# A change to a kernel

A Trainium2 kernel in raw Bass. Each change is traced through the code before it is run; then its result is given, and at the end why.

## The inputs

From the reference program:

~~~python
D_MODEL = 1024
BATCH = 1
SEQ = 512
DEPTH = 2
GRID_W = 64
CTX_LEN = 256
HEAD_DIM = 64
FOURIER_GROUPS = 4
FOURIER_GROUP_DIM = 64
FOURIER_WIDTH = FOURIER_GROUPS * FOURIER_GROUP_DIM
RET_HEADS = 4
RET_DK = 64
RET_DV = 64
RET_QK_WIDTH = RET_HEADS * RET_DK
RET_WIDTH = RET_HEADS * RET_DV
RET_CHUNK = 128
ATT_HEADS = 8
ATT_KV_HEADS = 2
ATT_GROUP = ATT_HEADS // ATT_KV_HEADS
ATT_WIDTH = ATT_HEADS * HEAD_DIM
ATT_KV_WIDTH = ATT_KV_HEADS * HEAD_DIM
WINDOW = 128
ATT_BLOCK = 128
KEY_SPAN = ATT_BLOCK + 2 * WINDOW
D_MIX = FOURIER_WIDTH + RET_WIDTH + ATT_WIDTH
D_FF = 2816
N_MOD = 9
ROPE_BASE = 10000.0
ROPE_AXIS_PAIRS = HEAD_DIM // 4
NORM_EPS = 1e-6
NEG_INF = -1e30
IN_SIZES = (FOURIER_WIDTH, RET_QK_WIDTH, RET_QK_WIDTH, RET_WIDTH, RET_WIDTH, ATT_WIDTH, ATT_KV_WIDTH, ATT_KV_WIDTH)
IN_OFFSETS = tuple(int(o) for o in np.cumsum(IN_SIZES)[:-1])
D_IN = int(sum(IN_SIZES))
kernel_name = 'hybrid_fourier_retention_swa_macaron_dit'
def setup_inputs(seed: int = 0) -> dict:
    key = jax.random.key(seed)
    ks = jax.random.split(key, 16)
    nrm = jax.random.normal
    f32 = jnp.float32
    x = nrm(ks[0], (BATCH, SEQ, D_MODEL), f32)
    c = nrm(ks[1], (BATCH, D_MODEL), f32)
    ctx = nrm(ks[2], (BATCH, CTX_LEN, D_MODEL), f32)
    c_ctx = nrm(ks[3], (D_MODEL,), f32)
    norm_w = 1.0 + 0.05 * nrm(ks[4], (DEPTH, 3, D_MODEL), f32)
    w_ada = nrm(ks[5], (DEPTH, D_MODEL, N_MOD * D_MODEL), f32) * (0.5 * D_MODEL ** -0.5)
    b_ada = 0.02 * nrm(ks[6], (DEPTH, N_MOD * D_MODEL), f32)
    ffn_w_in = nrm(ks[7], (DEPTH, 2, D_MODEL, 2 * D_FF), f32) * (D_MODEL ** -0.5)
    ffn_w_out = nrm(ks[8], (DEPTH, 2, D_FF, D_MODEL), f32) * (D_FF ** -0.5)
    w_in = nrm(ks[9], (DEPTH, D_MODEL, D_IN), f32) * (D_MODEL ** -0.5)
    w_o = nrm(ks[10], (DEPTH, D_MIX, D_MODEL), f32) * (D_MIX ** -0.5)
    base_logit = jnp.asarray(np.log(2.0 ** (5.0 + np.arange(RET_HEADS)) - 1.0).astype(np.float32))
    ret_decay = base_logit[None, None, :] + 0.1 * nrm(ks[11], (DEPTH, 2, RET_HEADS), f32)
    ret_gn_w = 1.0 + 0.05 * nrm(ks[12], (DEPTH, RET_WIDTH), f32)
    attn_sink = 0.5 * nrm(ks[13], (DEPTH, ATT_HEADS), f32)
    final_norm_w = 1.0 + 0.05 * nrm(ks[14], (D_MODEL,), f32)
    return {'x': x, 'c': c, 'ctx': ctx, 'c_ctx': c_ctx, 'norm_w': norm_w, 'w_ada': w_ada, 'b_ada': b_ada,
            'ffn_w_in': ffn_w_in, 'ffn_w_out': ffn_w_out, 'w_in': w_in, 'w_o': w_o, 'ret_decay': ret_decay,
            'ret_gn_w': ret_gn_w, 'attn_sink': attn_sink, 'final_norm_w': final_norm_w}
def setup_inputs(seed=0):
    import zlib
    import numpy as np
    out = dict(_drawn_inputs(seed))
    spreads = {}
    factors = {'ret_gn_w': 8.0, 'attn_sink': 44.893}
    for name, (base, spread) in spreads.items():
        noise = np.random.default_rng([zlib.crc32(name.encode()), seed]).standard_normal(out[name].shape)
        drawn = base * np.exp(spread * noise) if base else spread * noise
        out[name] = jnp.asarray(drawn.astype(out[name].dtype))
    for name, factor in factors.items():
        out[name] = (out[name] * factor).astype(out[name].dtype)
    return out
~~~

## The kernel

This version passes the check below. Parts that the changes do not touch are left out, as marked.

~~~python
import numpy as np
import concourse.bass as bass
from concourse import mybir
from contextlib import ExitStack
P = 128
D = 1024
KD = D // P
SEQ = 512
CTX = 256
TOK = SEQ + CTX
DEPTH = 2
DFF = 2816
# ... lines 13 to 21 left out
F_T, RQ_T, RK_T, RV_T, RG_T, AQ_T, AK_T, AV_T = 0, 2, 4, 6, 8, 10, 14, 15
# ... lines 23 to 59 left out
def transformer(nc, x, c, ctx_in, c_ctx, norm_w, w_ada, b_ada, ffn_w_in, ffn_w_out, w_in, w_o,
# ... lines 61 to 67 left out
    with ctx:
        def sem(name):
            return ctx.enter_context(nc.semaphore(name))
        sizes = dict(h=KD * TOK * 4, xhi=KD * TOK * 4, xlo=KD * TOK * 4, ahi=HALF * TOK * 4,
# ... lines 72 to 80 left out
        a0, x0, m0 = start["ahi"], start["xhi"], start["m"]
# ... lines 82 to 86 left out
        xhi = place("xhi", [P, KD, TOK], f32r, start["xhi"])
        xlo = place("xlo", [P, KD, TOK], f32r, start["xlo"])
# ... lines 89 to 91 left out
        whi = place("whi", [P, 2, HALF, P], f32r, start["whi"])
        wlo = place("wlo", [P, 2, HALF, P], f32r, start["wlo"])
        ada = [place(f"ada{q}", [P, ADA_TILES // ADA_PIECES, 2 * P], f32, at) for q, at in enumerate(
            (start["ada"], start["ada"] + 4096, start["m"] + 2 * TOK * 4, start["m"] + 2 * TOK * 4 + 4096))]
        rstd = place("rstd", [P, TOK], f32, m0)
        tnorm = place("tnorm", [P, 4, TOK], f32, m0 + TOK * 4)
        xfull = place("xfull", [P, 2, TOK], f32, m0 + 3 * TOK * 4)
        gate = place("gate", [P, TOK], f32, m0 + TOK * 4)
        xtok = place("xtok", [P, TOK // P, D], f32, start["alo"])
        chunk_bytes = KD * 4 * P * 4
        ada_first = [place(f"ada_first{q}", [P, KD, 4 * P], f32, at) for q, at in enumerate(
            (x0, x0 + chunk_bytes, a0, a0 + chunk_bytes))]
        part_first = place("part_first", [P, ADA_FIRST * P], f32, start["alo"] + TOK // P * D * 4)
        rows = place("rows", [P, 3, P], f32, m0)
        window_sb = place("window_sb", [P, 2 * P], f32, m0 + TOK * 4)
        t0 = a0 + WIN_TILES * TOK * 4
        z = place("z", [P, WIN_TILES, TOK], f32, a0)
        dft_sb = place("dft_sb", [P, 2, SEQ // P, SEQ], f32, t0)
        rope_sb = place("rope_sb", [P, 2, SEQ], f32, m0)
        swapped = place("swapped", [P, SEQ], f32, m0 + 2 * SEQ * 4)
        pq = place("pq", [P, TOK // P, 4 * P], f32, m0)
        vret = place("vret", [P, TOK // P, 2 * P], f32, m0)
        xlo0 = start["xlo"]
        kdk = place("kdk", [P, TOK // P, RH, 2, HD], f32, xlo0 + 4 * TOK * 4)
        qd = [place(f"qd{hd}", [P, TOK], f32, x0 + k * TOK * 4) for hd, k in enumerate((2, 3, 6, 7))]
# ... lines 117 to 120 left out
        sdec = [place(f"sdec{b}", [P, 2, P], f32, t0 + at) for b, at in enumerate((0, 1024, 2048, 14336))]
        osq = place("osq", [P, 2, TOK], f32, x0 + 4 * TOK * 4)
        zt = [a0 + k * TOK * 4 for k in range(WIN_TILES)]
# ... lines 124 to 131 left out
        wfin = place("wfin", [P, D], f32, x0)
        osb = place("osb", [P, 2, D], f32, x0 + D * 4)
        junk = place("junk", [P, D], f32, x0 + 3 * D * 4)
# ... lines 135 to 141 left out
        part = sb("part", [P, 2 * P])
# ... lines 143 to 177 left out
        s_w = [sem(f"weights_ready{s}") for s in range(2)]
        s_unit = [sem(f"unit_done{s}") for s in range(2)]
        s_free = [sem(f"psum_read{s}") for s in range(2)]
# ... lines 181 to 208 left out
        s_xh = sem("xhi_ready")
        s_xn = sem("xn_ready")
# ... lines 211 to 290 left out
        def h_value(m, k):
            if m == 0:
                return 1
            i = max(i for i, ph in enumerate(phases) if ph[2] == m - 1)
# ... lines 295 to 300 left out
        def norm_parts(m):
            cut = SEQ if norm_tokens(m) == TOK else SEQ // 2
            return [(0, cut), (cut, norm_tokens(m))]
        def acc_count(m, part, n):
            base = 2 if m == 0 else (KD + 2) + (KD + 4) * (m - 1) + 2
            return base + n + 1 + (2 * part if m and n >= KD - 2 else 0)
        def sq_count(m, part, n):
            base = 0 if m == 0 else KD + (KD + 2) * (m - 1)
            return base + n + 1 + (2 * part if m and n >= KD - 2 else 0)
# ... lines 310 to 316 stand in the diff
            kind, l, m, hf = phases[i][:4]
            b, in_steps, out_steps = ADA_STEPS.get((l, m % 3 // 2, hf), (0, 0, 0))
            skip = 1 if kind == "in" and hf == 0 else 0
            count = {"in": in_steps, "out": out_steps}.get(kind, 0)
            b += 2 * (in_steps if kind == "out" else 0) - 2 * skip
            runs, at = [], 0
            if skip:
                runs, at = [(0, 1, None, l)], 1
# ... lines 325 to 357 left out
        def _(sp):
# ... lines 359 to 380 left out
            def load_unit(i, s, j, src, wait):
                if wait is not None:
                    sp.wait_ge(s_w[s], wait)
# ... lines 384 to 391 left out
            for i, (kind, l, m, hf, units, kt) in enumerate(phases):
# ... lines 393 to 401 left out
                elif kind == "out":
# ... lines 403 to 409 left out
                if kind in ("in", "out"):
                    for a, e, b, layer in ada_runs(i, units // 2):
# ... lines 412 to 429 left out
                        if kind == "in" and hf == 0 and a == 1 and b is not None:
                            load_step(1, None, layer)
                            sp.wait_ge(s_xn, xn_count(m, 1, KD - 1))
# ... lines 433 to 436 left out
                elif kind == "win":
                    for n in range(WIN_TILES):
                        if n == 4:
                            sp.wait_ge(s_xn, xn_count(m, 1, KD - 1))
# ... lines 441 to 443 left out
                        if AQ_T <= n < AK_T:
                            sp.wait_ge(s_w[n % 2], j0 + n // 2)
# ... lines 446 to 462 left out
            for s in range(2):
                sp.wait_ge(s_free[s], h_value(NS, KD - 2))
# ... lines 465 to 471 left out
        def _(pool):
# ... lines 473 to 475 left out
            def low(out, src, high):
                return nc.gpsimd.tensor_tensor(out, src, high.bitcast(f32), ALU.subtract)
            for l in range(DEPTH):
# ... lines 479 to 488 left out
                for v in range(KV_HEADS):
                    own = slice(HD * v, HD * v + HD)
                    pool.wait_ge(s_kh[l], 2 * v + 2)
                    for half in range(2):
                        low(ak_lo[v][HD * half:HD * half + HD, :], z[own, AK_T, :], ak_hi[v][own, :]
                            ).then_inc(s_kl[l], 1)
                for t in range(GROUP):
                    for v in range(KV_HEADS):
# ... lines 497 to 499 left out
                        low(st[oth, 0:tq], z[own, AQ_T + t, 0:tq], st[own, 0:tq]).then_inc(s_ql[l], 1)
        @blk.tensor
        def _(pe):
            def split_product(s, kt, i, hi, lo, t, before):
                parts = [(0, SEQ)] + ([(SEQ, TOK)] if t == TOK else [])
                last = None
                for k in range(kt):
                    if before is not None:
                        before(k)
                    for n, (w, v) in enumerate(((whi, hi), (whi, lo), (wlo, hi))):
                        for p0, p1 in parts:
                            last = nc.tensor.matmul(pg[s][:, p0:p1], w[:, s, k], v[:, k, p0:p1],
                                                    start=(k == 0 and n == 0), stop=(k == kt - 1 and n == 2))
                last.then_inc(s_unit[s], 1)
            def unit(i, s, j, hi, lo, t, before=None):
                pe.wait_ge(s_w[s], j + (pair0(i) + 1))
                pe.wait_ge(s_free[s], read_value(i, j - 1))
                split_product(s, phases[i][5], i, hi, lo, t, before)
            def ada_fold(t, i):
                pe.wait_ge(s_sum, sum_value(t, i) + ADA_TILES)
                pe.wait_ge(s_mod, i + t // 2)
                for b in range(2):
                    last = nc.tensor.matmul(pa[1][:, 2 * b:2 * b + 2], part[:, b * P:(b + 1) * P], halves,
# ... lines 523 to 526 left out
            for r, n in enumerate((MT, MT, 68)):
# ... lines 528 to 537 left out
            def first_modulation(q):
                pe.wait_ge(s_ada0[q], 32)
                if q >= 2:
                    pe.wait_ge(s_mod, 2 * (q - 1))
                for k in range(KD):
                    j = k % 4
                    last = nc.tensor.matmul(pa[q % 2][32 * j:32 * j + 32, :], cond[:, k], ada_first[q][:, k],
                                            start=(k < 4), stop=(k >= 4))
                last.then_inc(s_ada_first, 1)
            def first_fold(q):
                pe.wait_ge(s_part0[q % 2], q // 2 + 1)
                for t in range(4):
                    last = nc.tensor.matmul(pa[q % 2][:, 2 * t:2 * t + 2],
                                            part_first[:, (4 * q + t) * P:(4 * q + t + 1) * P], fold,
                                            start=True, stop=True)
                last.then_inc(s_fold0, 1)
            pe.wait_ge(s_cond, 1)
            pe.wait_ge(s_ones, 3)
            def square_sums(m, part_):
                p0, p1 = norm_parts(m)[part_]
                pe.wait_ge(s_acc, acc_count(m, part_, KD - 1))
                nc.tensor.matmul(pn[:, 512 * part_:512 * part_ + p1 - p0], ones[:, :], rstd[:, p0:p1],
                                 start=True, stop=True).then_inc(s_ss, 1)
            def part_product(s, k, kt, hi, lo, p0, p1, c0):
                for n, (w, v) in enumerate(((whi, hi), (whi, lo), (wlo, hi))):
                    last = nc.tensor.matmul(pg[s][:, c0:c0 + p1 - p0], w[:, s, k], v[:, k, p0:p1],
                                            start=(k == 0 and n == 0), stop=(k == kt - 1 and n == 2))
                return last
            def last_pair(i, hi, lo):
                m, kt, j = next_norm(i), phases[i][5], phases[i][4] // 2 - 1
                for part_, (p0, p1) in enumerate(norm_parts(m)):
                    for s in range(2):
                        if part_ == 0:
                            pe.wait_ge(s_w[s], j + pair0(i) + 1)
                            pe.wait_ge(s_free[s], read_value(i, j - 1))
                        for k in range(kt):
                            last = part_product(s, k, kt, hi, lo, p0, p1, 512 * part_)
                            if part_ == 1 and s == 0 and k == KD - 1:
                                square_sums(m, 0)
                        last.then_inc(s_unit[s] if part_ else s_early, 1)
# ... lines 578 to 590 stand in the diff
                        order = [(0, k) for k in range(half)] + [(1, k) for k in range(half)] + [
                            (s, k) for k in range(half, KD) for s in range(2)]
                    elif part_ == 0:
                        order = [(s, half * b + k) for b in range(2) for s in range(2) for k in range(half)]
                    else:
                        order = [(s, k) for s in range(2) for k in range(KD)]
                    for s, k in order:
                        if part_ == 0 and k == 0:
                            pe.wait_ge(s_w[s], pair0(i) + 1)
                            pe.wait_ge(s_free[s], read_value(i, -1))
                        if s == 0:
                            pe.wait_ge(s_xn, xn_count(m, part_, k))
                        last = part_product(s, k, KD, xhi, xlo, p0, p1, p0)
                        if k == KD - 1 and part_ == len(parts) - 1:
# ... lines 605 to 617 stand in the diff
                for s in range(2):
                    pe.wait_ge(s_free[s], read_value(i, WIN_TILES // 2 - 1))
                pe.wait_ge(s_zr[l], len(ROPE_TILES))
                for tt in range(nt):
                    if tt >= 2:
                        pe.wait_ge(s_pq[l][tt % 2], tt // 2)
                    for ft in range(2):
                        last = nc.tensor.matmul(pa[tt % 2][:, ft * 256:ft * 256 + 256],
# ... lines 626 to 658 left out
                def chunk_kv(s):
# ... lines 660 to 664 left out
                    for dr, tt in enumerate((fwd[s], bwd[s])):
# ... lines 666 to 693 left out
                def variance(p):
# ... lines 695 to 697 left out
                    for p0, p1 in [(0, SEQ)] + ([(SEQ, TOK)] if tq == TOK else []):
                        last = nc.tensor.matmul(pn[:, p0:p1], block, osq[:, p, p0:p1], start=True, stop=True)
                    last.then_inc(s_var[l], 1)
                units = att_units(l)
                def att_scores(q):
# ... lines 703 to 709 left out
                    if nk:
                        c0 = SEQ - nk * P
                        sides = ([(c0, 0)] if n > 0 else []) + ([(SEQ - P, 1)] if n < SEQ // P - 1 else [])
                        for part_, (k, first_) in enumerate(((ak_hi, True), (ak_lo, False))):
# ... lines 714 to 754 left out
                def att_values(q):
# ... lines 756 to 764 left out
                    for j, kt in enumerate(tiles):
# ... lines 766 to 776 left out
                    if q + 2 < len(units):
                        att_scores(q + 2)
                    if q < len(units):
                        att_transpose(q)
                    if 1 <= q <= len(units):
                        att_values(q - 1)
            for i, (kind, l, m, hf, units, kt) in enumerate(phases):
                t = tokens(i)
# ... lines 785 to 791 stand in the diff
                        with pe.Fori(a, e) as f:
                            unit(i, 0, f, xhi, xlo, t)
                            unit(i, 1, f, xhi, xlo, t)
                            if b is not None:
                                ada_fold(b, f)
                elif kind == "out":
                    n = units // 2 - (next_norm(i) is not None)
                    for a, e, b, _ in ada_runs(i, n):
# ... lines 800 to 806 left out
                elif kind == "win":
                    first_pair(i, win_tokens(l, 0))
# ... lines 809 to 815 left out
                    for b, e, tw in runs:
                        if tw == TOK:
                            pe.wait_ge(s_xn, xn_count(m, 1, KD - 1))
                        with pe.Fori(b, e) as j:
                            unit(i, 0, j, xhi, xlo, tw)
                            unit(i, 1, j, xhi, xlo, tw)
                    mix(i, l)
                else:
                    pe.wait_ge(s_y[l], y_count(l))
                    with pe.Fori(0, units // 2 - 1) as j:
                        unit(i, 0, j, xhi, xlo, t)
                        unit(i, 1, j, xhi, xlo, t)
                    last_pair(i, xhi, xlo)
            for s in range(2):
                pe.wait_ge(s_free[s], h_value(NS, KD - 2))
# ... lines 831 to 835 left out
        def _(act):
# ... lines 837 to 841 left out
            def split_hi(i, s, j, after=None):
                act.wait_ge(s_raw[s], raw_value(i, j))
                if i or not isinstance(j, int) or j:
                    act.wait_ge(s_unit[s], j + pair0(i))
                nk = phases[i][5]
                nc.scalar.copy(whi[:, s, 0:nk], raw[:, s, 0:nk]).then_inc(s_whi[s], 1)
            def square(m, k, s, value):
                t = norm_tokens(m)
                col = slice(k, k + 1) if isinstance(k, int) else ds(k, 1)
                act.wait_ge(s_free[s], value)
# ... lines 852 to 854 left out
            def square_part(i, part_, s):
                m = next_norm(i)
                p0, p1 = norm_parts(m)[part_]
                if part_ == 0:
                    act.wait_ge(s_h0, 2 * (m - 1) + s + 1)
                    act.wait_ge(s_acc, acc_count(m, 0, KD - 4 + s))
                else:
                    act.wait_ge(s_free[s], read_value(i, phases[i][4] // 2 - 1))
                nc.scalar.activation(xfull[:, s, p0:p1], h[:, KD - 2 + s, p0:p1], ACT.Square).then_inc(s_sq, 1)
# ... lines 864 to 872 left out
            for tt in range(0, TOK // P, 2):
                act.wait_ge(s_xT, tt + 1)
                nc.scalar.copy(h[:, :, tt * P:(tt + 1) * P], pg[0][:, :].rearrange("p (k t) -> p k t", k=KD)
                               ).then_inc(s_xTr[0] if tt < 4 else s_free[0], 1)
            split_hi(0, 0, 0)
            split_hi(0, 1, 0)
            act.wait_ge(s_free[1], 1)
            for k in range(KD):
                square(0, k, k % 2, 1)
            def copy_first(q):
                act.wait_ge(s_ada_first, q + 1)
                nc.scalar.copy(part_first[:, q * 512:(q + 1) * 512], pa[0]).then_inc(s_part0[0], 1)
            copy_first(0)
            def decays():
                act.wait_ge(s_lgd, 1)
                link(nc.scalar.activation(lgt[:, 1], lgt[:, 0], ACT.Exp, scale=-1.0))
                nc.scalar.activation(lgt[:, 2], lgt[:, 1], ACT.Ln, bias=1.0).then_inc(s_lg, 1)
            def norm(i, m):
                def root(part_):
                    p0, p1 = norm_parts(m)[part_]
                    act.wait_ge(s_ss, 2 * m + part_ + 1)
                    link(nc.scalar.activation(rstd[:, p0:p1], pn[:, 512 * part_:512 * part_ + p1 - p0], ACT.Ln,
                                              bias=eps[:, :], scale=1.0 / D))
                    nc.scalar.activation(rstd[:, p0:p1], rstd[:, p0:p1], ACT.Exp, scale=-0.5).then_inc(s_r, 1)
                def shift_hi(part_, k):
                    p0, p1 = norm_parts(m)[part_]
                    v = 1 if p0 >= SEQ else 0
                    act.wait_ge(s_t, xn_count(m, part_, k))
                    nc.scalar.activation(xhi[:, k, p0:p1], tnorm[:, k % 4, p0:p1], ACT.Identity,
                                         bias=mod[:, shift + k, v:v + 1]).then_inc(s_xh, 1)
# ... lines 903 to 927 stand in the diff
                def query_copies(hd):
                    b = hd % 2
                    for half in range(2):
                        last = nc.scalar.copy(qd[hd][HD * half:HD * half + HD, 0:tq],
                                              z[HD * b:HD * b + HD, RQ_T + hd // 2, 0:tq])
                    last.then_inc(s_qc[l], 1)
                def att_keys_hi():
                    for v in range(KV_HEADS):
# ... lines 936 to 949 left out
                act.wait_ge(s_unit[1], pair0(i) + WIN_TILES // 2)
# ... lines 951 to 966 left out
                for ft in range(2):
                    act.wait_ge(s_f2[l], ft + 1)
                    nc.scalar.copy(xhi[:, ft, 0:tq], (pn, pg[0])[ft][:, 0:tq]).then_inc(s_yhi[l], 1)
# ... lines 970 to 981 left out
                for q in range(len(units) + 4):
# ... lines 983 to 1003 left out
                    if q >= 4 and q % 2 == 0:
# ... lines 1005 to 1007 left out
                        nc.scalar.copy(xhi[:, 4 + t, n * P:(n + 1) * P], pa[pr % 2][:, P:2 * P]).then_inc(s_yhi[l], 1)
# ... lines 1009 to 1014 left out
            for i, (kind, l, m, hf, units, kt) in enumerate(phases):
# ... lines 1016 to 1020 left out
                if kind == "in":
                    def step(f, nxt, jn, b):
                        act.wait_ge(s_unit[0], f + (j0 + 1))
# ... lines 1024 to 1028 left out
                        nc.scalar.activation(gate[:, 0:t], pg[0][:, 0:t], ACT.Silu).then_inc(s_free[0], 1)
                        split_hi(nxt, 0, jn)
                        split_hi(nxt, 1, jn)
# ... lines 1032 to 1040 left out
                elif kind in ("out", "wo"):
                    def step(j, nxt, jn, b):
                        for s in range(2):
                            if nxt < len(phases):
                                split_hi(nxt, s, jn)
# ... lines 1046 to 1052 left out
                    else:
                        square_part(i, 0, 0)
                        square_part(i, 0, 1)
                else:
                    for n in range(WIN_TILES):
                        s, tw = n % 2, win_tokens(l, n)
                        act.wait_ge(s_unit[s], j0 + n // 2 + 1)
                        if RG_T <= n < AQ_T:
                            nc.scalar.activation(z[:, n, 0:tw], pg[s][:, 0:tw], ACT.Silu).then_inc(s_free[s], 1)
                        else:
                            scaled = RK_T <= n < RV_T or AQ_T <= n < AK_T
                            nc.scalar.mul(z[:, n, 0:tw], pg[s][:, 0:tw], HD ** -0.5 if scaled else 1.0
# ... lines 1065 to 1070 stand in the diff
                act.wait_ge(s_fT, tt + 1)
                b = slice(tt, tt + 1)
                link(nc.scalar.activation(junk[:, :], pfin[tt][:, :], ACT.Square, accum_out=fstat[:, b]))
                link(nc.scalar.activation(fstat[:, b], fstat[:, b], ACT.Ln, bias=eps[:, :], scale=1.0 / D))
                nc.scalar.activation(fstat[:, b], fstat[:, b], ACT.Exp, scale=-0.5).then_inc(s_fs, 1)
        @blk.vector
        def _(dve):
            chain = [0]
            def mark(ins):
# ... lines 1080 to 1084 left out
            def split_lo(i, s, j):
                dve.wait_ge(s_whi[s], j + (pair0(i) + 1))
                nk = phases[i][5]
                nc.vector.tensor_sub(wlo[:, s, 0:nk], raw[:, s, 0:nk], whi[:, s, 0:nk].bitcast(f32)
                                     ).then_inc(s_w[s], 1)
# ... lines 1090 to 1104 left out
            for tt in range(1, TOK // P, 2):
                dve.wait_ge(s_xT, tt + 1)
                nc.vector.tensor_copy(h[:, :, tt * P:(tt + 1) * P], pg[1][:, :].rearrange("p (k t) -> p k t", k=KD)
                                      ).then_inc(s_xTr[1] if tt < 4 else s_free[1], 1)
            for k in range(KD):
                sum_squares(0, k, k % 2)
            split_lo(0, 0, 0)
            split_lo(0, 1, 0)
            def copy_first(q):
                dve.wait_ge(s_ada_first, q + 1)
                nc.vector.tensor_copy(part_first[:, q * 512:(q + 1) * 512], pa[1]).then_inc(s_part0[1], 1)
            def read_first(q):
                dve.wait_ge(s_fold0, q + 1)
                for g in range(2):
                    c = slice(g * KD + 2 * q, g * KD + 2 * q + 2)
                    nc.vector.tensor_tensor(mod[:, c], pa[q % 2][:, 4 * g:4 * g + 4].rearrange("p (t v) -> p t v", v=2),
                                            bias[:, c].unsqueeze(2).broadcast_to([P, 2, 2]), ALU.add
                                            ).then_inc(s_mod, 1)
                dve.wait_ge(s_mod, 2 * q + 2)
                k = slice(2 * q, 2 * q + 2)
# ... lines 1125 to 1134 stand in the diff
                link(nc.vector.tensor_scalar(nlg[:, :], lgt[:, 0], 0.0, None, ALU.is_equal))
                link(nc.vector.tensor_tensor(lgt[:, 0], lgt[:, 0], nlg[:, :], ALU.add))
                link(nc.vector.tensor_tensor(lgt[:, 2], lgt[:, 2], nlg[:, :], ALU.add))
                link(nc.vector.reciprocal(lgt[:, 0], lgt[:, 0]))
                link(nc.vector.tensor_tensor(lgt[:, 2], lgt[:, 2], lgt[:, 0], ALU.mult))
                link(nc.vector.tensor_tensor(lgt[:, 2], lgt[:, 2], lgt[:, 1], ALU.mult))
                link(nc.vector.scalar_tensor_tensor(lg[:, :], lg[:, :], 0.0, lgt[:, 2], ALU.min, ALU.subtract))
                link(nc.vector.tensor_scalar(nlg[:, :], lg[:, :], -1.0, None, ALU.mult))
                for l in range(DEPTH):
                    for dr in range(2):
                        own, b = slice(HD * dr, HD * dr + HD), (2 * l + dr) * RH
                        link(nc.vector.tensor_copy(lgq[own, l], lg[own, b:b + RH]))
            def sum_ada(t, i, q):
                dve.wait_ge(s_ada[q], i * 32 + (16 * (t - ADA_FIRST) + 32))
                for a in range(ADA_TILES // ADA_PIECES):
                    n = q * (ADA_TILES // ADA_PIECES) + a
                    if n == 0:
                        dve.wait_ge(s_fold, i + (t - ADA_FIRST) // 2)
                        ins = nc.vector.tensor_scalar(part[:, :], ada[q][:, a], cond2[:, 0:1], None, ALU.mult)
                    else:
                        dve.wait_ge(s_sum, sum_value(t, i) + n)
                        ins = nc.vector.scalar_tensor_tensor(part[:, :], ada[q][:, a], cond2[:, n:n + 1], part[:, :],
# ... lines 1157 to 1174 left out
            def add_part(i, part_, s):
                m = next_norm(i)
                p0, p1 = norm_parts(m)[part_]
                n, v = KD - 2 + s, 1 if p0 >= SEQ else 0
                if part_:
                    dve.wait_ge(s_unit[s], pair0(i) + phases[i][4] // 2)
                else:
                    dve.wait_ge(s_early, 2 * (m - 1) + s + 1)
                nc.vector.scalar_tensor_tensor(h[:, n, p0:p1], pg[s][:, 512 * part_:512 * part_ + p1 - p0],
                                               gcol[:, n, v:v + 1], h[:, n, p0:p1], ALU.mult, ALU.add
                                               ).then_inc(s_free[s] if part_ else s_h0, 1)
            def sum_part(m, part_, s):
                p0, p1 = norm_parts(m)[part_]
                dve.wait_ge(s_sq, sq_count(m, part_, KD - 2 + s))
                dve.wait_ge(s_acc, acc_count(m, part_, KD - 2 + s) - 1)
                nc.vector.tensor_tensor(rstd[:, p0:p1], rstd[:, p0:p1], xfull[:, s, p0:p1], ALU.add
                                        ).then_inc(s_acc, 1)
            def norm(i, m):
                shift = m // 3 * MT + m % 3 * 3 * KD
                def scaled(part_, k):
                    p0, p1 = norm_parts(m)[part_]
                    v = 1 if p0 >= SEQ else 0
                    dve.wait_ge(s_r, 2 * m + part_ + 1)
                    dve.wait_ge(s_coef, coef_count(m, k))
                    if k >= 4:
                        dve.wait_ge(s_xn, xn_count(m, part_, k - 4))
                    nc.vector.scalar_tensor_tensor(tnorm[:, k % 4, p0:p1], h[:, k, p0:p1], acol[:, k, v:v + 1],
                                                   rstd[:, p0:p1], ALU.mult, ALU.mult).then_inc(s_t, 1)
                def low(part_, k):
                    p0, p1 = norm_parts(m)[part_]
                    v = 1 if p0 >= SEQ else 0
                    dve.wait_ge(s_xh, xn_count(m, part_, k))
# ... lines 1207 to 1232 stand in the diff
                for k in range(KD):
# ... lines 1234 to 1241 stand in the diff
                col = slice(n, n + 1) if isinstance(n, int) else ds(n, 1)
                for v, (p0, p1) in enumerate([(0, SEQ)] + ([(SEQ, TOK)] if t == TOK else [])):
                    hv = h[:, col, p0:p1].rearrange("p o t -> p (o t)")
                    last = nc.vector.scalar_tensor_tensor(hv, pg[s][:, p0:p1], gcol[:, col, v:v + 1].rearrange(
                        "p o v -> p (o v)"), hv, ALU.mult, ALU.add)
                last.then_inc(s_free[s], 1)
            def y_low(l, k, src, p0, p1, hi_count):
                dve.wait_ge(s_yhi[l], hi_count)
                nc.vector.tensor_sub(xlo[:, k, p0:p1], src, xhi[:, k, p0:p1].bitcast(f32)).then_inc(s_y[l], 1)
            def mix(i, l):
# ... lines 1252 to 1316 left out
                def ret_post(p, stage):
# ... lines 1318 to 1321 left out
                    elif stage == 1:
                        link(nc.vector.scalar_tensor_tensor(o, o, vecs[:, 64 + 2 * l + p:65 + 2 * l + p],
                                                            z[:, RG_T + p, 0:tq], ALU.mult, ALU.mult))
                    elif stage == 2:
                        link(nc.vector.tensor_copy(xhi[:, 2 + p, 0:tq], o))
                    else:
                        nc.vector.tensor_sub(xlo[:, 2 + p, 0:tq], o, xhi[:, 2 + p, 0:tq].bitcast(f32)
# ... lines 1329 to 1347 left out
                for q in range(-1, len(units) + 3):
# ... lines 1349 to 1376 left out
                    if pr is not None:
                        dve.wait_ge(s_av[l], 2 * pr + 2)
                        dve.wait_ge(s_dv, rden_done)
                        nc.vector.tensor_tensor(otok[:, pr % 2].rearrange("p (s f) -> p s f", s=2),
                                                pa[pr % 2][:, 0:P].rearrange("p (s f) -> p s f", s=2),
                                                rden[:, p].unsqueeze(2).broadcast_to([P, 2, HD]), ALU.mult
                                                ).then_inc(s_o[l], 1)
                    if q >= 4 and q % 2 == 0:
# ... lines 1385 to 1393 stand in the diff
                j0 = pair0(i)
                more = i + 1 < len(phases)
                if kind in ("in", "win") and hf == 0:
                    norm(i - 1, m)
                if kind == "in":
                    def step(f, nxt, jn, b):
                        if b is not None:
                            sum_ada(b, f, 0)
                            sum_ada(b, f, 1)
                        split_lo(nxt, 0, jn)
# ... lines 1404 to 1406 left out
                        dve.wait_ge(s_unit[1], f + (j0 + 1))
                        dve.wait_ge(s_free[0], read_value(i, f))
# ... lines 1409 to 1411 left out
                        nc.vector.tensor_tensor(gate[:, 0:t], gate[:, 0:t], pg[1][:, 0:t], ALU.mult
                                                ).then_inc(s_free[1], 1)
                        dve.wait_ge(s_free[1], read_value(i, f))
# ... lines 1415 to 1417 left out
                        split_lo(nxt, 1, jn)
# ... lines 1419 to 1429 left out
                elif kind in ("out", "wo"):
# ... lines 1431 to 1435 left out
                    for a, e, b, _ in ada_runs(i, units // 2 - 1):
                        with dve.Fori(a, e) as j:
                            for s in range(2):
# ... lines 1439 to 1442 left out
                                split_lo(i, s, j + 1)
# ... lines 1444 to 1447 left out
                    if nn is None:
                        for s in range(2):
                            add_branch(i, s, units // 2 - 1, units - 2 + s)
                            if more:
                                split_lo(i + 1, s, 0)
                    else:
                        coefficients(nn)
                        for s in range(2):
                            add_part(i, 0, s)
                            sum_part(nn, 0, s)
                        add_part(i, 1, 0)
                else:
                    for n in range(WIN_TILES):
                        s = n % 2
                        if n in ROPE_TILES:
                            dve.wait_ge(s_free[s], read_value(i, n // 2))
                            if n == ROPE_TILES[0]:
                                dve.wait_ge(s_rope[l], 16)
                            else:
                                dve.wait_ge(s_zr[l], ROPE_TILES.index(n))
                            zn = z[:, n, 0:SEQ]
                            link(nc.vector.stream_shuffle(swapped[:, :], zn, [(a + 16) % 32 for a in range(32)]))
                            link(nc.vector.tensor_tensor(zn, zn, rope_sb[:, 0], ALU.mult))
                            link(nc.vector.tensor_tensor(swapped[:, :], swapped[:, :], rope_sb[:, 1], ALU.mult))
# ... lines 1472 to 1477 stand in the diff
                dve.wait_ge(s_fs, tt + 1)
                if tt >= 2:
                    dve.wait_ge(s_out[tt % 2], 16)
                nc.vector.scalar_tensor_tensor(osb[:, tt % 2], pfin[tt][:, :], fstat[:, tt:tt + 1],
                                               wfin[:, :], ALU.mult, ALU.mult).then_inc(s_fo, 1)
INPUTS = ['x', 'c', 'ctx', 'c_ctx', 'norm_w', 'w_ada', 'b_ada', 'ffn_w_in', 'ffn_w_out', 'w_in', 'w_o',
          'ret_decay', 'ret_gn_w', 'attn_sink', 'final_norm_w']
def kernel(**inputs):
# ... lines 1486 to 1498 left out
~~~

## The check

Each version is built for the chip and then run in the instruction-level simulator with its race detector on. The run must end, and the outputs must be finite and agree with the reference within bounds. A version can fail by a data race, a semaphore race, a deadlock, NaN or inf, wrong values, a read of memory that it has not written, or a refusal by the build. The simulator fills memory that was never written with NaN and refuses most reads of bytes that still belong to an earlier tile.

## Change 1, to the kernel above

~~~diff
--- before.py
+++ after.py
@@ -310,7 +310,7 @@
         def coef_count(m, k):
             return k // 2 + 1 if m == 0 else KD // 2 + m
         def xn_count(m, part, k):
-            return KD * (2 * m + part) + k + 1
+            return 2 * k + part + 1 if m == 0 else KD * (2 * m + part) + k + 1
         def win_tokens(l, n):
             return TOK if l < DEPTH - 1 or n in (4, 5, 6, 7, 14, 15) else SEQ
         def ada_runs(i, n):
@@ -578,13 +578,6 @@
             def first_pair(i, t):
                 m = phases[i][2]
                 parts = norm_parts(m) if t == norm_tokens(m) else norm_parts(m)[0:1]
-                if m == 0:
-                    first_modulation(0)
-                    first_modulation(1)
-                    square_sums(m, 0)
-                    first_fold(0)
-                    first_fold(1)
-                    first_modulation(2)
                 for part_, (p0, p1) in enumerate(parts):
                     half = KD // 2
                     if part_ < len(parts) - 1:
@@ -605,13 +598,30 @@
                             last.then_inc(s_unit[s], 1)
                         if part_ == 0 and (s, k) == (0, 1):
                             square_sums(m, 1)
-                        if m == 0 and part_ == 0:
-                            if (s, k) == (0, 1):
-                                first_fold(2)
-                            if (s, k) == (0, 3):
-                                first_modulation(3)
-                            if (s, k) == (1, 1):
-                                first_fold(3)
+            def opening_pair(i):
+                first_modulation(0)
+                square_sums(0, 0)
+                square_sums(0, 1)
+                first_fold(0)
+                first_modulation(1)
+                for s in range(2):
+                    pe.wait_ge(s_w[s], 1)
+                    pe.wait_ge(s_free[s], 1)
+                for k in range(KD - 2):
+                    for part_, (p0, p1) in enumerate(norm_parts(0)):
+                        pe.wait_ge(s_xn, xn_count(0, part_, k))
+                        for s in range(2):
+                            part_product(s, k, KD, xhi, xlo, p0, p1, p0)
+                    if k % 2 == 0:
+                        first_fold(k // 2 + 1)
+                    elif k // 2 + 2 < 4:
+                        first_modulation(k // 2 + 2)
+                for s in range(2):
+                    for k in range(KD - 2, KD):
+                        for part_, (p0, p1) in enumerate(norm_parts(0)):
+                            pe.wait_ge(s_xn, xn_count(0, part_, k))
+                            last = part_product(s, k, KD, xhi, xlo, p0, p1, p0)
+                    last.then_inc(s_unit[s], 1)
             def mix(i, l):
                 nt = TOK // P if l < DEPTH - 1 else SEQ // P
                 tq = nt * P
@@ -785,7 +795,10 @@
                 if kind == "in":
                     for a, e, b, _ in ada_runs(i, units // 2):
                         if hf == 0 and a == 0:
-                            first_pair(i, t)
+                            if i == 0:
+                                opening_pair(i)
+                            else:
+                                first_pair(i, t)
                             a = 1
                             if a == e:
                                 continue
@@ -903,25 +916,26 @@
                 shift = m // 3 * MT + m % 3 * 3 * KD
                 nc.scalar.preload_act_table_set("natural_log_exp_and_others")
                 root(0)
-                if m:
-                    split_hi(i + 1, 0, 0)
+                if m == 0:
+                    root(1)
+                    for k in range(KD):
+                        if k == 4:
+                            copy_first(2)
+                        shift_hi(0, k)
+                        shift_hi(1, k)
+                    return
+                split_hi(i + 1, 0, 0)
                 shift_hi(0, 0)
-                if m:
-                    square_part(i, 1, 0)
+                square_part(i, 1, 0)
                 shift_hi(0, 1)
-                if m:
-                    split_hi(i + 1, 1, 0)
-                    square_part(i, 1, 1)
+                split_hi(i + 1, 1, 0)
+                square_part(i, 1, 1)
                 for k in range(2, KD):
-                    if m == 0 and k == 2:
-                        copy_first(2)
                     shift_hi(0, k)
                     if k == 5:
                         root(1)
                 for k in range(KD):
                     shift_hi(1, k)
-                if m == 0:
-                    decays()
             def mix(i, l):
                 nt = TOK // P if l < DEPTH - 1 else SEQ // P
                 tq = nt * P
@@ -1065,6 +1079,8 @@
                                           ).then_inc(s_free[s], 1)
                         nxt, jn = (i, n // 2 + 1) if n + 2 < WIN_TILES else (i + 1, 0)
                         split_hi(nxt, s, jn)
+                        if l == 0 and n == 1:
+                            decays()
                     mix(i, l)
             nc.scalar.preload_act_table_set("natural_log_exp_and_others")
             for tt in range(SEQ // P):
@@ -1125,10 +1141,11 @@
                 nc.vector.scalar_tensor_tensor(acol[:, k], mod[:, KD + 2 * q:KD + 2 * q + 2], 1.0,
                                                vecs[:, k].unsqueeze(2).broadcast_to([P, 2, 2]),
                                                ALU.add, ALU.mult).then_inc(s_coef, 1)
-            def decays():
+            def decay_logits():
                 dve.wait_ge(s_vec, 16 * 3)
                 link(nc.vector.tensor_scalar(lgt[:, 1], lg[:, :], -1.0, None, ALU.mult))
                 nc.vector.tensor_tensor(lgt[:, 0], lg[:, :], lgt[:, 1], ALU.max).then_inc(s_lgd, 1)
+            def decays():
                 dve.wait_ge(s_lg, 1)
                 dve.wait_ge(s_lgd, 1)
                 link(nc.vector.tensor_scalar(lgt[:, 0], lgt[:, 1], 1.0, -1.0, ALU.add, ALU.add))
@@ -1207,26 +1224,34 @@
                     nc.vector.scalar_tensor_tensor(xlo[:, k, p0:p1], tnorm[:, k % 4, p0:p1],
                                                    mod[:, shift + k, v:v + 1], xhi[:, k, p0:p1].bitcast(f32),
                                                    ALU.add, ALU.subtract).then_inc(s_xn, 1)
+                if m == 0:
+                    for q in range(4):
+                        if q == 3:
+                            copy_first(3)
+                        read_first(q)
+                        scaled(0, 2 * q)
+                        scaled(1, 2 * q)
+                        low(0, 2 * q)
+                        scaled(0, 2 * q + 1)
+                        low(1, 2 * q)
+                        scaled(1, 2 * q + 1)
+                        if q == 0:
+                            copy_first(1)
+                        low(0, 2 * q + 1)
+                        low(1, 2 * q + 1)
+                    return
                 scaled(0, 0)
                 scaled(0, 1)
                 low(0, 0)
-                if m:
-                    split_lo(i + 1, 0, 0)
+                split_lo(i + 1, 0, 0)
                 scaled(0, 2)
                 low(0, 1)
-                if m:
-                    sum_part(m, 1, 0)
-                    add_part(i, 1, 1)
-                    split_lo(i + 1, 1, 0)
-                    sum_part(m, 1, 1)
+                sum_part(m, 1, 0)
+                add_part(i, 1, 1)
+                split_lo(i + 1, 1, 0)
+                sum_part(m, 1, 1)
                 for k in range(2, KD):
                     if k + 1 < KD:
-                        if m == 0 and k == 3:
-                            read_first(2)
-                        if m == 0 and k == 4:
-                            copy_first(3)
-                        if m == 0 and k == 5:
-                            read_first(3)
                         scaled(0, k + 1)
                     low(0, k)
                 scaled(1, 0)
@@ -1234,8 +1259,8 @@
                     if k + 1 < KD:
                         scaled(1, k + 1)
                     low(1, k)
-                if m == 0:
-                    decays()
+                if m == 1:
+                    decay_logits()
             def add_branch(i, s, j, n):
                 dve.wait_ge(s_unit[s], j + (pair0(i) + 1))
                 t = tokens(i)
@@ -1385,9 +1410,6 @@
                         out = (q - 4) // 2
                         n, t, _ = units[2 * out]
                         y_low(l, 4 + t, pa[out % 2][:, P:2 * P], n * P, (n + 1) * P, 3 + out)
-            copy_first(1)
-            read_first(0)
-            read_first(1)
             dve.wait_ge(s_cond, 5)
             for i, (kind, l, m, hf, units, kt) in enumerate(phases):
                 t = tokens(i)
@@ -1472,6 +1494,8 @@
                             nc.vector.tensor_tensor(zn, zn, swapped[:, :], ALU.add).then_inc(s_zr[l], 1)
                         nxt, jn = (i, n // 2 + 1) if n + 2 < WIN_TILES else (i + 1, 0)
                         split_lo(nxt, s, jn)
+                        if l == 0 and n == 6:
+                            decays()
                     mix(i, l)
             dve.wait_ge(s_wf, 16)
             for tt in range(SEQ // P):
~~~

### Trace

1. The hunks in order:
- `xn_count`: m = 0 now counts `2 * k + part + 1`. It touches every wait on `s_xn`, `s_t` and `s_xh` in norm 0.
- `first_pair`: the m = 0 preamble and the inner folds go.
- `opening_pair` (PE): a new order over `pa[0]`, `pa[1]`, `pn`, `pg[0]`, `pg[1]`, `ada_first`, `part_first`, `xhi`, `xlo`.
- PE phase loop: i = 0 calls `opening_pair`.
- ACT `norm`: m = 0 takes its own path (both roots, then `shift_hi` in pairs, `copy_first(2)` at k = 4); `decays()` leaves.
- ACT win loop: `decays()` at l = 0, n = 1.
- DVE `decays` splits into `decay_logits` and `decays`.
- DVE `norm`: m = 0 takes its own path with `read_first(q)`, `copy_first(1)` and `copy_first(3)` inside; `decay_logits()` at m = 1.
- DVE before the phase loop: `copy_first(1)`, `read_first(0)`, `read_first(1)` go.
- DVE win loop: `decays()` at l = 0, n = 6.

2. Count order at m = 0. DVE increments `s_xn` in `low` in the order (0,0), (1,0), (0,1), (1,1), ..., giving 1, 2, 3, 4, ..., and `2k + part + 1` gives the same. `scaled` runs (0,0), (1,0), (0,1), (1,1), so `s_t` agrees. ACT runs `shift_hi(0, k)`, `shift_hi(1, k)`, so `s_xh` agrees. The last value is 2·7 + 1 + 1 = 16. The old formula gave 8·1 + 7 + 1 = 16, so SP's wait `xn_count(m, 1, KD - 1)` keeps its constant, and m = 1 starts at 8·2 + 0 + 1 = 17, which follows on. Closed.

3. tnorm slots. Slot k % 4 is reused at k = 4, where `scaled` waits for `xn_count(0, part, 0)`: 1 or 2, already reached in q = 0. That count follows the `low` that read the slot, and `low` follows the `shift_hi` that read it. Closed.

4. Is there a deadlock in the opening?
- PE: modulation(0) raises `s_ada_first` to 1. Both square sums wait for `acc_count(0, ., 7)` = 10, raised by DVE's initial sums. fold(0) waits for `s_part0[0]` ≥ 1 from ACT `copy_first(0)`. Then modulation(1) raises `s_ada_first` to 2.
- DVE q = 0: `read_first(0)` needs `s_fold0` ≥ 1; `scaled` needs `s_r` 1 and 2, which ACT's two roots give from `s_ss` 1 and 2. `copy_first(1)` needs `s_ada_first` ≥ 2, before any wait of PE on `s_xn`.
- PE k = 0 waits for `s_xn` 1 and 2, then fold(1) needs `s_part0[1]` ≥ 1 from `copy_first(1)`. k = 1 waits for 3 and 4, and modulation(2) needs `s_mod` ≥ 2, which `read_first(0)` gave.
- DVE q = 1 needs `s_fold0` ≥ 2. PE k = 2 waits for 5 and 6, then fold(2) needs `s_part0[0]` ≥ 2 from ACT `copy_first(2)`, placed after shifts up to k = 3. Those need only `scaled` of q = 1.
- PE k = 3 waits for 7 and 8, and modulation(3) needs `s_mod` ≥ 4. DVE q = 2 needs fold(2). At q = 3 `copy_first(3)` needs `s_ada_first` ≥ 4, then fold(3), placed after PE k = 4 (9 and 10, from q = 2), needs `s_part0[1]` ≥ 2.
- PE k = 6 and 7 wait up to 16. No cycle.

5. PSUM groups in `opening_pair`. For each s the parts are columns 0:512 and 512:768, different 2 KiB banks. The Trainium skill's page on PSUM says the first matmul's flag clears bits only in the bank it writes. Each bank gets one start (k = 0, n = 0) and one chain, so interleaving s and part breaks no sum. Closed.

6. `pa` reuse. modulation(2) rewrites `pa[0]` after `s_mod` ≥ 2, i.e. after `read_first(0)`. fold(1) rewrites `pa[1]` after `copy_first(1)`. modulation(3) waits for `s_mod` ≥ 4. Closed.

7. The memory under `ada_first`. `chunk_bytes = KD * 4 * P * 4` = 16,384. `ada_first[0]` covers x0 + 0 to 16,384, and `ada_first[1]` covers x0 + 16,384 to 32,768. `xhi` is `KD * TOK * 4` = 24,576 bytes, so `ada_first[1]` runs 8,192 bytes beyond it. The printed sizes are listed `h`, `xhi`, `xlo`, `ahi`; the lines that turn sizes into starts are left out. With starts in the listed order `xlo` begins at x0 + 24,576, and `xlo[:, 0]` is x0 + 24,576 to 27,648, inside `ada_first[1]`.

8. Does `xhi` suffer? `xhi[:, 0]` to `[:, 4]` and part of `[:, 5]` lie in `ada_first[0]`. Its last reader is modulation(0), and ACT has waited for `s_ada_first` ≥ 1 in `copy_first(0)`. `xhi[:, 5]` reaches past 16,384; its shift needs `s_t` 11, from DVE q = 2, after `copy_first(1)` waited for `s_ada_first` ≥ 2. Closed.

9. Does `xlo` suffer? PE order is `first_fold(0)`, then `first_modulation(1)`, which reads `ada_first[1][:, k]` for k = 0..7; the last four slices are x0 + 24,576 onward. DVE q = 0 order is `read_first(0)`, `scaled(0, 0)`, `scaled(1, 0)`, `low(0, 0)`, and only after `low(1, 0)` and `scaled(1, 1)` does `copy_first(1)` wait for `s_ada_first` ≥ 2. `low(0, 0)` writes `xlo[:, 0, 0:512]`, x0 + 24,576 to 26,624, the bytes of `ada_first[1][:, 4]`.
The waits before it: `s_fold0` ≥ 1 (raised before modulation(1)), `s_mod` ≥ 2, `s_r` ≥ 1 and 2 (from the square sums, before modulation(1)), `s_coef` ≥ 1, `s_xh` ≥ 1. ACT's `shift_hi(0, 0)` waits only for `s_t` ≥ 1. None implies modulation(1), nor `s_ada0[1]` ≥ 32, the DMA that fills those bytes.

10. Was it ordered before? The removed block ran `copy_first(1)`, which waits for `s_ada_first` ≥ 2, before any norm, so every `low` followed modulation(1). The change took that wait away from in front of `low(0, 0)` and `low(1, 0)`. Nothing replaces it. PE is still streaming eight 512-column matmuls while DVE needs only a few operations, so real overlap is likely as well.

11. Decays. `decay_logits` runs in norm m = 1, before the win phase. ACT at n = 1 waits for `s_lgd` ≥ 1, and DVE at n = 6 waits for `s_lg` ≥ 1. ACT reaches n = 1 without n = 6, so no cycle. The readers of `lg` are mostly left out; nothing printed breaks.

12. The opening has no deadlock and its counts are right. The first fault is the unordered pair in the opening: DVE's write of `xlo[:, 0]` against PE's read of `ada_first[1]` in `first_modulation(1)` (and against its DMA load). It rests on `xlo` following `xhi`, as the sizes list shows. The race detector should report it before any value is compared. The forecast is a data race.

Verdict before the run: it fails with a data race (chance of passing: 8 in 100).

### Result

The version failed with a data race.

~~~text
RaceCondition: Single-core race (core 0)
WRITE(xlo_51) without proper synchronization with prior op READ(ada_first1_67) which is PE instruction #70, but this WRITE is only synchronized with PE instructions through #65.
Prior Instruction I-1279 :  PE Matmult out=[dt.float32@p67_set+512:[[1024, 32], [1, 512]]] in=[dt.float32@ada_first1_67_set+2048:[[4096, 128], [1, 512]], dt.float32@cond_set+128:[[256, 128], [1, 32]]] start_tensor_calc=False stop_tensor_calc=True tile_size=(128, 32) tile_position=(0, 0) 
Current Instruction I-9870 : DVE TensorScalarPtr wait:S[xhi_ready]>=1 out=[dt.float32r@xlo_51_set:[[6144, 128], [1, 512]]] in=[dt.float32@tnorm_62_set:[[3072, 128], [1, 512]], dt.float32@mod_set:[[288, 128], [1, 1]], dt.float32@xhi_50_set:[[6144, 128], [1, 512]]] op0=AluOpType.add reverse0=False op1=AluOpType.subtract reverse1=False apply_transpose=False is_tensor_scalar_addr=False is_scalar_tensor_tensor=True is_tensor_tensor_scan=False negate_second_output=False  update:S[xn_ready]++1
~~~

## Trying a fix

Step 9 found this fault. `xlo_51` is written by `low(0, 0)`, which waits only for `xhi_ready` ≥ 1; PE #70 is the k = 4 read of `ada_first1_67` (+2048 elements) in `first_modulation(1)`, while DVE is ordered through #65. `copy_first(1)` must precede that write.

~~~diff
--- before.py
+++ after.py
@@ -1232,10 +1232,10 @@
                         scaled(0, 2 * q)
                         scaled(1, 2 * q)
+                        if q == 0:
+                            copy_first(1)
                         low(0, 2 * q)
                         scaled(0, 2 * q + 1)
                         low(1, 2 * q)
                         scaled(1, 2 * q + 1)
-                        if q == 0:
-                            copy_first(1)
                         low(0, 2 * q + 1)
                         low(1, 2 * q + 1)
~~~

The wait `s_ada_first` ≥ 2 in `copy_first(1)` now orders all of `first_modulation(1)`, and through it the load, before every `low`. PE reaches that modulation without any wait on `s_xn`, so no cycle arises, and all increment orders stay. The later `copy_first` calls guard buffers at `a0`, which norm 0 does not write. The main risk is a hidden fault where the moved decays meet left-out readers or storage. Chance of passing: 82 in 100.

The patched version passed the check.

The pass confirms that the moved wait orders the write behind PE's reads and that the new opening finishes; the patched version was not run on a chip. The patch cures the fault. It gives up part of an overlap: in q = 0, `low(0, 0)`, `scaled(0, 1)`, `low(1, 0)` and `scaled(1, 1)` now follow `first_modulation(1)`. The two `scaled` calls write `tnorm` and name none of its buffers. That `tnorm` lies clear of `ada_first[1]`, and that norm 0 writes nothing in the buffers at `a0`, rests on the left-out lines that set the starts. The printed code shows no second place to mend.

## Why change 1 failed

The rule is the message's: a write that overlaps bytes of another engine's earlier read needs synchronization with that read, whatever the names of the two tensors. The Trainium skill's architecture page calls unsynced concurrent access to the same memory a real hazard, so a chip could compute a wrong modulation. Whether the timing overlaps there was not run. In the earlier kernel `copy_first(1)` stood before the phase loop and protected the same bytes.

The trace in hindsight. Step 9 decided it, with the exact pair, and it holds. Its DMA pair is not named by the message. Step 7 rested on left-out layout lines, and the message settles that doubt, since the two tensors meet where the step put them. Step 5 assumed `pg`'s bank alignment, and step 11 left unseen readers of `lg` open. The patched version keeps the counts, PE's opening order and the decay placement, so for the check those doubts are settled too.

To carry over. When a reorder moves a wait such as `copy_first(1)` later, list every buffer that shares bytes with what that wait guarded, compute the byte ranges, and find every conflicting access to those bytes that now precedes the wait and that no other wait orders.
